# A change to a kernel

A Trainium2 kernel in raw Bass. Each change is traced through the code before it is run; then its result is given, and at the end why.

## The inputs

From the reference program:

~~~python
D_MODEL = 1024
BATCH = 1
SEQ = 256
DEPTH = 2
MEM_LEN = 256
EPS = 1e-6
D_FF = 2816
CONV_WIDTH = 3
CONV_CH = D_MODEL // 2
SWA_HEADS = 8
SWA_KV_HEADS = 2
SWA_HEAD_DIM = 64
WINDOW = 128
MOBA_HEADS = 8
MOBA_KV_HEADS = 4
MOBA_HEAD_DIM = D_MODEL // MOBA_HEADS
MOBA_BLOCK = 256
MOBA_TOPK = 3
MOBA_Q_CHUNK = 16
REL_BUCKETS = 32
REL_MAX_DIST = 128
REL_HEADS = SWA_HEADS
XA_HEADS = 4
XA_HEAD_DIM = 128
XA_W = XA_HEADS * XA_HEAD_DIM
N_EVEN = (DEPTH + 1) // 2
N_ODD = DEPTH // 2
SWA_Q_W = SWA_HEADS * SWA_HEAD_DIM
SWA_KV_W = SWA_KV_HEADS * SWA_HEAD_DIM
EVEN_IN = 3 * CONV_CH + SWA_Q_W + 2 * SWA_KV_W
EVEN_MIX = CONV_CH + SWA_Q_W
MOBA_Q_W = MOBA_HEADS * MOBA_HEAD_DIM
MOBA_KV_W = MOBA_KV_HEADS * MOBA_HEAD_DIM
ODD_IN = MOBA_Q_W + 2 * MOBA_KV_W
DEPTH_2 = 1
CHUNK = 64
D_PLE = 256
D_CONV = 512
CONV_WIDTH_2 = 31
N_HEADS_GLA = 4
D_GLA_K = 256
D_GLA_V = 512
HEAD_K = D_GLA_K // N_HEADS_GLA
HEAD_V = D_GLA_V // N_HEADS_GLA
GATE_RANK = 16
GATE_TAU = 16.0
def setup_inputs(seed=0):
    out = dict(first_inputs(seed))
    for name, value in second_inputs(seed + 1).items():
        if name != "x":
            out[name + "_2"] = value
    return out
def setup_inputs(seed=0):
    import zlib
    import numpy as np
    out = dict(_drawn_inputs(seed))
    spreads = {}
    factors = {'ffn1_norm': 3.516,
     'ev_sinks': 4.247,
     'xa_norm': 8.0,
     'mem_norm': 8.0,
     'ffn2_norm': 5.214,
     'conv_b_2': 3.878,
     'conv_ln_g_2': 3.096,
     'conv_ln_b_2': 8.0,
     'gate_b_2': 3.905,
     'gla_norm_2': 3.432,
     'ffn2_norm_2': 3.567,
     'ple_norm_2': 7.155}
    for name, (base, spread) in spreads.items():
        noise = np.random.default_rng([zlib.crc32(name.encode()), seed]).standard_normal(out[name].shape)
        drawn = base * np.exp(spread * noise) if base else spread * noise
        out[name] = __import__('jax').numpy.asarray(drawn.astype(out[name].dtype))
    for name, factor in factors.items():
        out[name] = (out[name] * factor).astype(out[name].dtype)
    return out
~~~

## The kernel

This version passes the check below. Parts that the changes do not touch are left out, as marked.

~~~python
from contextlib import ExitStack
import numpy as np
import concourse.bass as bass
from concourse import mybir
P = 128
T = 256
NT = T // P
D = 1024
KD = D // P
FF = 2816
UC = 256
NJ = FF // UC
HALF = 1024
SWA_GROUPS = [(0, [0, 1, 2, 3], 128), (0, [4, 5, 6, 7], 128)] + [(1, [h, h + 1], 256) for h in (0, 2, 4, 6)]
MOBA_GROUPS = SWA_GROUPS
XA_GROUPS = [(t, [h, h + 1], 256) for t in range(2) for h in (0, 2)]
# ... lines 17 to 22 stand in the diff
EPS = 1e-6
MASKED = -1e38
# ... lines 25 to 34 left out
VECTORS, COL_OF, _at = [], {}, 0
# ... lines 36 to 41 left out
    COL_OF[_name] = _at
# ... lines 43 to 54 left out
class Counter:
    def __init__(self, eng, sems):
        self.eng, self.sems, self.seen = eng, sems, {n: 0 for n in sems}
    def next(self, name, n=1):
        self.seen[name] += n
        self.eng.wait_ge(self.sems[name], self.seen[name])
    def skip(self, name, n):
        self.seen[name] += n
def build(nc, a, out):
    units = []
    def col_unit(w, c0):
        units.append((COLS, w.rearrange("(k p) f -> p k f", p=P)[:, :, c0:c0 + UC]))
    def row_unit(w, r0):
        units.append((ROWS, w[r0:r0 + UC, :].rearrange("(s p) n -> p s n", p=P)))
# ... lines 69 to 77 left out
    def ffn(gate, up, down):
        ffns.append((len(units), gate, up, down))
        ffn_units(gate, up, down)
# ... lines 81 to 83 left out
    def rows_of(w):
        for r in range(0, w.shape[0], UC):
            row_unit(w, r)
# ... lines 87 to 111 left out
    for c in (1024, 1280, 0, 512, 256, 768, 1536, 1792, 2048, 2304):
        col_unit(w, c)
    for r in (512, 768, 0, 256):
# ... lines 115 to 122 stand in the diff
        in_slot[u % RAW] += 32 if kind == PAIRED else 16
        landed.append(in_slot[u % RAW])
    with ExitStack() as ctx:
# ... lines 126 to 131 left out
        xT_hi = sb("xT_hi", [P, KD, T], F32R)
        xT_lo = sb("xT_lo", [P, KD, T], F32R)
# ... lines 134 to 143 left out
        ident = sb("ident", [P, P])
# ... lines 145 to 152 left out
        bank = ctx.enter_context(nc.psum_tensor("bank", [P, 8, 512], F32))
# ... lines 154 to 190 left out
        g_q, g_k = arena[:, 3200:3712], arena[:, 3712:4224]
# ... lines 192 to 208 left out
        p_out = arena[:, 7168:9216].rearrange("p (t d) -> p t d", t=NT)
        ple_gate = arena[:, 9216:11264].rearrange("p (t d) -> p t d", t=NT)
        def tap_diag(tile, j):
            hi, lo = (memT_hi, memT_lo) if tile == 2 else (yT_hi, yT_lo)
# ... lines 213 to 227 left out
        sem = {n: ctx.enter_context(nc.semaphore(n)) for n in names}
        raw_ready = [ctx.enter_context(nc.semaphore(f"raw_ready{i}")) for i in range(RAW)]
        block = ctx.enter_context(nc.Block())
        def d_bank(t, n):
            return bank[:, 4 + 2 * t + n, :]
        def raw_half(v):
            kind = units[v // 2][0]
            slot = raw[:, (v // 2) % RAW, :]
            hi, lo = w_hi[:, v % SPL, :], w_lo[:, v % SPL, :]
# ... lines 237 to 245 left out
        FFN_HALVES = 2 * 3 * NJ
# ... lines 247 to 249 left out
        def _(sp):
            def load(u, src, i=None):
# ... lines 252 to 258 left out
                elif kind == PAIRED:
                    for h in range(2):
                        dst = raw[:, slot, h * HALF:(h + 1) * HALF].rearrange("p (k c) -> p k c", k=KD)
                        sp.dma_start(dst, src[:, :, h, :]).then_inc(raw_ready[slot], 16)
                    return
                elif kind == ROWS:
                    dst = raw[:, slot, :].rearrange("p (s n) -> p s n", s=2)
                else:
                    dst = raw[:, slot, :].rearrange("p (k f) -> p k f", k=KD)
# ... lines 268 to 270 left out
            while u < len(units):
                if done < len(ffns) and u == ffns[done][0]:
                    _, gate, up, down = ffns[done]
# ... lines 274 to 298 left out
        def _(pool):
# ... lines 300 to 311 left out
            for b in range(32):
                lo, hi = 256 - starts[b + 1], 256 - starts[b]
# ... lines 314 to 329 left out
            for n, m in enumerate((conv_c[:, 0, :], conv_u, conv_c[:, 1, :], conv_u, conv_b[:, 0, :], conv_b[:, 1, :])):
                pool.wait_ge(sem["nat_sb"], 2 + n)
                m = m.rearrange("p (s t) -> p s t", s=2)
                pool.tensor_tensor(m, m, scale_row[:, None, :].to_broadcast([P, 2, T]), ALU.mult)\
                    .then_inc(sem["scaled"], 1)
            pool.wait_ge(sem["max_ready"], 6)
            pool.dma_start(bias[:, :, :].rearrange("p h c -> p (h c)"), bias_dram).then_inc(sem["bias_loaded"], 16)
            pool.wait_ge(sem["half_done"], 2 * ffns[3][0])
# ... lines 338 to 352 left out
            for tile in range(DVE_TILES, 4):
                hi, lo = (memT_hi, memT_lo) if tile == 2 else (yT_hi, yT_lo)
# ... lines 355 to 361 left out
            for n in range(2):
                pool.wait_ge(sem["nat_sb"], NAT_BEFORE_2 + 1 + 2 * n)
                m = glu[:, 2 * n:2 * n + 2, PAD:PAD + T]
                pool.tensor_tensor(m, m, scale_row[:, None, :].to_broadcast([P, 2, T]), ALU.mult)\
                    .then_inc(sem["scaled"], 1)
        N_GLA_CONST = 5 + 2 + 3
        @block.scalar
        def _(act):
            c = Counter(act, sem)
            v_next = [0]
            def split(i=None, v=None):
                v = v_next[0] if v is None else v
                if v >= n_half:
                    return
                slot = (v // 2) % RAW
                if v % 2 == 0:
                    need = landed[v // 2]
                    act.wait_ge(raw_ready[slot], need if i is None else need + 16 * LOOP_HALVES // 2 // RAW * i)
                if v >= SPL:
                    need = v - SPL + 1
                    act.wait_ge(sem["half_done"], need if i is None else need + LOOP_HALVES * i)
                src, hi, _ = raw_half(v)
                act.activation(hi, src, ACT.Copy).then_inc(sem["hi_ready"], 1)
                if i is None:
                    v_next[0] += 1
            def splits(n):
                for _ in range(n):
                    split()
            def mean_square(t, src=x, dst=mean_sq):
                if c.seen["mean_sq"]:
                    act.wait_ge(sem["mean_sq"], c.seen["mean_sq"])
                c.skip("mean_sq", 1)
                act.activation(junk, src[:, t, :], ACT.Square, scale=1.0 / 32,
# ... lines 395 to 402 stand in the diff
                        src = bank[:, 4 + k // 2, (k % 2) * T:(k % 2 + 1) * T]
                    else:
                        c.next("xT_psum")
                        src = bank[:, k, 0:T]
                    last = act.activation(hi[:, k, :], src, ACT.Copy, scale=gain_of(gain, k))
# ... lines 408 to 427 stand in the diff
                act.wait_ge(sem["gate_scaled"], plus(f.j0 + j + 1, 2))
# ... lines 429 to 432 left out
                act.activation(hid_hi[:, 2 * jb:2 * jb + 2, :], hidden[:, jb, :].rearrange("p (s t) -> p s t", s=2),
                               ACT.Copy).then_inc(sem["hidden_hi_ready"], 1)
# ... lines 435 to 446 left out
            def ffn():
                f = Ffn()
                f.v0, f.j0 = 2 * ffns[n_ffn[0]][0], NJ * n_ffn[0]
                assert v_next[0] == f.v0 + LEAD
                n_ffn[0] += 1
                ffn_step(f, 0)
                if n_ffn[0] == 1:
                    memory_norm()
                if n_ffn[0] == 6:
                    y_hi(1, lambda n: (yT_hi[:, 0:2, :], halves(bank[:, 5, :])))
                ffn_step(f, 1)
                with act.Fori(0, LOOPS) as i:
# ... lines 459 to 465 stand in the diff
                act.activation(dst, src, func).then_inc(sem["nat_sb"], 1)
            def evac_nat(n, dst, b, func=ACT.Copy):
                act.wait_ge(sem["half_done"], n)
# ... lines 469 to 471 left out
            def halves(m):
                return m.rearrange("p (s t) -> p s t", s=2)
            def softmax_exp(groups, sinks, scale=1.0, from_psum=False):
                for g, (t, heads, nk) in enumerate(groups):
                    c.next("max_ready")
                    for n in range(len(heads)):
                        m = 4 * g + n
                        dst = prob[:, g, n * nk:(n + 1) * nk]
# ... lines 480 to 493 left out
            def y_hi(n_banks, dst):
                for n in range(n_banks):
                    c.next("out_psum")
                    d, s = dst(n)
                    act.activation(d, s, ACT.Copy).then_inc(sem["y_hi_ready"], 1)
# ... lines 499 to 516 left out
            act.wait_ge(sem["half_done"], v + 6)
            for t in range(NT):
                last = act.activation(swa_v[:, t, :], bank[:, 3, t * P:(t + 1) * P], ACT.Copy,
                                      scale=rstd[:, t:t + 1])
# ... lines 521 to 543 left out
            splits(2)
# ... lines 545 to 551 stand in the diff
                splits(4)
                soft = softmax_exp(XA_GROUPS, False, 128.0 ** -0.5, from_psum=True)
                if kv:
                    mem_kv(4, lambda n: [next(soft) for _ in range(4 if n == 1 else 0)], (0, 1, 2))
                else:
                    for _ in soft:
# ... lines 558 to 564 stand in the diff
                    b = b0 + n % 2 if b0 == 6 else b0 + n
                    if n < 2:
                        evac(v + 2 + 2 * n, mem_k[:, 2 * n:2 * n + 2, :], b, src=halves(bank[:, b, :]))
# ... lines 568 to 585 left out
            for _ in soft:
                pass
# ... lines 588 to 594 stand in the diff
            norm("both")
            for t in range(NT):
                c.next("residual", 2)
# ... lines 598 to 613 left out
            act.activation(e_neg, g_cum, ACT.Exp, scale=-1.0 / 16).then_inc(sem["act_step"], 1)
# ... lines 615 to 617 left out
            act.activation(decay, decay_in, ACT.Exp, scale=1.0 / 16).then_inc(sem["act_step"], 1)
            c.next("act_step")
            for n in range(2):
                evac(v + 8 + 4 * n, glu[:, 2 * n:2 * n + 2, PAD:PAD + T], 1 + 2 * n, src=halves(bank[:, 1 + 2 * n, :]))
                splits(2)
                act.wait_ge(sem["proj_sb"], PROJ_BEFORE_2 + 4 + n)
                m = sig_b[:, 2 * n:2 * n + 2, :]
                act.activation(m, m, ACT.Sigmoid).then_inc(sem["nat_sb"], 1)
# ... lines 626 to 633 left out
            act.activation(k_nat, bank[:, 4, :], ACT.Copy).then_inc(sem["k_nat_ready"], 1)
# ... lines 635 to 648 left out
            for pair in (slice(0, 2), slice(2, 4)):
                c.next("ln_ready")
                for n in range(pair.start, pair.stop):
                    g, b = COL_OF["ln_g_2"] + n, COL_OF["ln_b_2"] + n
                    last = act.activation(conv_acc[:, n, :], centred[:, n, :], ACT.Silu, scale=cols[:, g:g + 1],
                                          bias=cols[:, b:b + 1])
# ... lines 655 to 678 stand in the diff
                mean_square(t)
        @block.vector
        def _(dve):
            c = Counter(dve, sem)
            v_next = [0]
# ... lines 684 to 686 left out
            def split(i=None, v=None):
                v = v_next[0] if v is None else v
                if v >= n_half:
                    return
                dve.wait_ge(sem["hi_ready"], v + 1 if i is None else v + 1 + LOOP_HALVES * i)
                src, hi, lo = raw_half(v)
                dve.tensor_tensor(lo, src, hi.bitcast(F32), ALU.subtract).then_inc(sem["lo_ready"], 1)
                if i is None:
                    v_next[0] += 1
            def splits(n):
                for _ in range(n):
                    split()
# ... lines 699 to 710 left out
            def rstd_of_both():
                c.next("mean_sq", 2)
# ... lines 713 to 720 stand in the diff
                        src = bank[:, 4 + k // 2, (k % 2) * T:(k % 2 + 1) * T]
                    else:
                        c.next("xT_hi_ready")
                        src = bank[:, k, 0:T]
                    last = dve.scalar_tensor_tensor(lo[:, k, :], src, gain_of(gain, k),
# ... lines 726 to 733 stand in the diff
                for t in range(NT):
                    last = dve.tensor_scalar(diag[:, t, :], ident[:, :], rstd[:, t:t + 1], None, ALU.mult)
                last.then_inc(sem["diag_ready"], 1)
            def final_norm():
                dve.wait_ge(sem["gain_loaded"], 16)
                for t in range(NT):
                    for n in range(2):
                        part = slice(n * 512, (n + 1) * 512)
                        dve.scalar_tensor_tensor(x[:, t, part], x[:, t, part], rstd[:, t:t + 1], gain_row[:, part],
                                                 ALU.mult, ALU.mult).then_inc(sem["residual"], 1)
# ... lines 744 to 749 left out
            def scaled(n, dst, b):
# ... lines 751 to 771 stand in the diff
                    scale_copy(4)
                both = scale_row[:, None, :].to_broadcast([P, 2, T])
                dve.wait_ge(sem["half_done"], plus(g_half + 2, LOOP_HALVES))
# ... lines 775 to 778 left out
                dve.wait_ge(sem["half_done"], plus(g_half + 4, LOOP_HALVES))
# ... lines 780 to 798 left out
            def ffn():
                f = Ffn()
                f.v0, f.j0 = 2 * ffns[n_ffn[0]][0], NJ * n_ffn[0]
                n_ffn[0] += 1
                ffn_step(f, 0)
                if n_ffn[0] == 1:
                    memory_norm()
                    for n in range(4):
                        c.next("bias_psum")
                        dve.tensor_copy(bias[:, 2 * n:2 * n + 2, :], halves(bank[:, 4 + n, :]))\
                            .then_inc(sem["bias_ready"], 1)
                if n_ffn[0] == 6:
                    y_lo(1, lambda n: (yT_lo[:, 0:2, :], halves(bank[:, 5, :]), yT_hi[:, 0:2, :]))
                ffn_step(f, 1)
                with dve.Fori(0, LOOPS) as i:
# ... lines 814 to 820 stand in the diff
                for g, (t, heads, nk) in enumerate(groups):
# ... lines 822 to 824 left out
                    if biased:
                        dst = prob[:, g, :].rearrange("p (h k) -> p h k", k=nk)
# ... lines 827 to 859 left out
            def y_lo(n_banks, dst):
                for n in range(n_banks):
                    c.next("y_hi_ready")
                    lo, src, hi = dst(n)
                    dve.tensor_tensor(lo, src, hi.bitcast(F32), ALU.subtract).then_inc(sem["y_lo_ready"], 1)
            def memory_norm():
# ... lines 866 to 873 left out
                link(dve.tensor_tensor(both_gains, cols[:, g:g + KD], bank[:, 7, T:T + KD], ALU.mult), "cols_ready")
                xT_los(COL_OF["mem"], memT_hi, memT_lo, by_bank=True)
# ... lines 876 to 885 stand in the diff
            dve.wait_ge(sem["sinks_loaded"], 16)
# ... lines 887 to 891 left out
            dve.wait_ge(sem["half_done"], v + 6)
            dve.tensor_tensor(swa_k, bank[:, 2, 0:T], scale_row[:, :], ALU.mult).then_inc(sem["proj_sb"], 1)
# ... lines 894 to 897 left out
            def conv(n):
                dve.wait_ge(sem["scaled"], 2 * n + 2)
# ... lines 900 to 930 left out
            for n in range(2):
                dve.wait_ge(sem["scaled"], 5 + n)
                dve.tensor_tensor(conv_y[:, n, :], conv_y[:, n, :], conv_b[:, n, :], ALU.mult)\
                    .then_inc(sem["conv_ready"], 1)
# ... lines 935 to 944 stand in the diff
                    scaled(v + 2 + 2 * n, q_sb[:, 2 * n:2 * n + 2, :], n)
                    splits(2)
                if kv:
                    splits(4)
                for _ in logits(XA_GROUPS, False, 128.0 ** -0.5, False):
                    pass
                for _ in normalise(XA_GROUPS, False):
                    pass
                if kv:
                    splits(2)
                probT_copies(XA_GROUPS, 1)
                y_lo(2, lambda n: (yT_lo[:, 0:4, n * P:(n + 1) * P], bank[:, n, :].rearrange("p (i q) -> p i q", i=4),
# ... lines 957 to 970 stand in the diff
                scaled(v + 2 + 2 * n, q_sb[:, 2 * n:2 * n + 2, :] if n < 4 else k_sb[:, 2 * n - 8:2 * n - 6, :], n)
# ... lines 972 to 991 left out
            y_lo(4, lambda n: (yT_lo[:, 4 * (n % 2):4 * (n % 2) + 4, (n // 2) * P:(n // 2 + 1) * P],
# ... lines 993 to 1012 stand in the diff
            for i in range(2):
                g = COL_OF["gate_b_2"] + i
# ... lines 1015 to 1029 left out
            dve.wait_ge(sem["proj_sb"], P1 + 3)
# ... lines 1031 to 1041 left out
            for n in range(2):
                dve.wait_ge(sem["nat_sb"], NAT_BEFORE_2 + 2 + 2 * n)
                dve.wait_ge(sem["scaled"], 6 + n + 1)
# ... lines 1045 to 1048 left out
            for n in range(DVE_TILES):
                b = COL_OF["conv_b_2"] + n
                dve.tensor_scalar(conv_acc[:, n, :], glu[:, n, 0:T], cols[:, w + n:w + n + 1], cols[:, b:b + 1],
                                  ALU.mult, ALU.add).then_inc(sem["conv_tap"], 1)
            def taps(lo, hi):
                with dve.Fori(lo, hi) as j:
                    for n in range(DVE_TILES):
                        dve.wait_ge(sem["conv_tap"], DVE_TILES * j + (n + 1 - DVE_TILES))
                        dve.scalar_tensor_tensor(conv_acc[:, n, :], glu[:, n, bass.ds(j, T)],
                                                 cols[:, bass.ds(4 * j + w + n, 1)], conv_acc[:, n, :],
                                                 ALU.mult, ALU.add).then_inc(sem["conv_tap"], 1)
# ... lines 1060 to 1063 left out
            for m, b in ((low_mask, 0), (up_mask, 2)):
                for h in range(2):
                    dst = score[:, h, :].rearrange("p (n t) -> p n t", n=4)
# ... lines 1067 to 1108 left out
            for pair in pairs:
                dve.tensor_tensor(centred[:, pair, :], centred[:, pair, :], ln_rstd[:, None, :].to_broadcast([P, 2, T]),
# ... lines 1111 to 1121 stand in the diff
                    part = slice(n * 512, (n + 1) * 512)
                    dve.wait_ge(sem["nat_sb"], NAT_BEFORE_2 + 8 + 2 + 2 * t + n + 1)
                    link(dve.tensor_tensor(ple_gate[:, t, part], ple_gate[:, t, part], p_out[:, t, part], ALU.mult))
                    dve.tensor_tensor(x[:, t, part], x[:, t, part], ple_gate[:, t, part], ALU.add)\
                        .then_inc(sem["residual"], 1)
# ... lines 1127 to 1132 left out
        def _(pe):
            c = Counter(pe, sem)
# ... lines 1135 to 1157 stand in the diff
                        last = products(dst[:, t, :], tuple(m[:, k, t * P:(t + 1) * P] for m in xs), w_cols(v, k),
                                        k == 0, k == KD - 1)
                last.then_inc(sem["half_done"], 1)
# ... lines 1161 to 1169 stand in the diff
                slot = v % SPL
                for t in range(NT):
# ... lines 1172 to 1175 left out
                last.then_inc(sem["half_done"], 2)
            def row_half(v, out_of, ys, tile, start, stop, i=None):
                split_ready(v, i)
                for t in range(NT):
                    for n in range(2):
# ... lines 1181 to 1226 stand in the diff
                    if j == NJ - 1:
                        last_rows(v, HID, 2 * (j % 2))
# ... lines 1229 to 1235 stand in the diff
                if n_ffn[0] == 1:
                    memory_and_vectors()
# ... lines 1238 to 1271 left out
            def memory_and_vectors():
# ... lines 1273 to 1278 left out
                pe.transpose(bank[:, 7, P:N_COLS], col_rows[0:n, 1, :], ident[0:n, 0:n]).then_inc(sem["vectors_psum"], 1)
# ... lines 1280 to 1282 left out
                for k in range(KD):
# ... lines 1284 to 1286 left out
                    if k % 2:
                        last.then_inc(sem["xT_psum"], 1)
# ... lines 1289 to 1303 left out
            pe.wait_ge(sem["first_gains_loaded"], 16)
# ... lines 1305 to 1315 stand in the diff
            natural(take(), bank[:, 3, 0:T].rearrange("p (t f) -> p t f", t=NT), X)
            col_unit(6, X)
# ... lines 1318 to 1334 left out
            for tile in (0, 1):
                row_half(take(), d_bank, Y, tile, False, False)
# ... lines 1337 to 1347 stand in the diff
                    c.next("nat_sb", 2)
                c.next("proj_sb", 2)
                score_groups(XA_GROUPS, lambda h, t: q_sb[:, h, t * P:(t + 1) * P], lambda h, nk: mem_k[:, h, :])
                if kv:
                    for b in (6, 7):
                        nat_unit(b, MEM)
                    c.next("nat_sb", 2)
                transpose_probs(XA_GROUPS)
                values(XA_GROUPS, lambda h, kb: mem_v[:, kb, h * P:(h + 1) * P],
                       lambda h, t: bank[:, t, h * P:(h + 1) * P], (3,))
# ... lines 1358 to 1372 stand in the diff
            c.next("nat_sb", 2)
# ... lines 1374 to 1381 left out
                   lambda h, t: bank[:, 4 + 2 * t + h // 4, (h % 4) * P:(h % 4 + 1) * P], (3, 7))
# ... lines 1383 to 1404 stand in the diff
                last = pe.matmul(bank[:, 7, i * T:(i + 1) * T], rank_w[:, i * P:(i + 1) * P], rank_x[:, :],
# ... lines 1406 to 1417 stand in the diff
            c.next("nat_sb", 4)
# ... lines 1419 to 1492 left out
            for tile in (0, 1):
                row_half(take(), d_bank, Y, tile, False, False)
# ... lines 1495 to 1508 stand in the diff
    from concourse.bass_utils import run_bass_kernel_spmd
# ... lines 1510 to 1519 left out
~~~

## The check

Each version is built for the chip and then run in the instruction-level simulator with its race detector on. The run must end, and the outputs must be finite and agree with the reference within bounds. A version can fail by a data race, a semaphore race, a deadlock, NaN or inf, wrong values, a read of memory that it has not written, or a refusal by the build. The simulator fills memory that was never written with NaN and refuses most reads of bytes that still belong to an earlier tile.

## Change 1, to the kernel above

~~~diff
--- before.py
+++ after.py
@@ -17,6 +17,7 @@
 PROJ_BEFORE_2 = 3 + 2 + 6 + 2
 NAT_BEFORE_2 = 7 + 4 + 2 + 4
 ACC_BEFORE_PLE = 3 * 11
+PLE_FIRST = 4
 RAW = 3
 SPL = 6
 LEAD = SPL - 1
@@ -115,8 +116,12 @@
         row_unit(a["w_out_2"][0], r)
     w = a["ffn2_w_in_2"][0]
     ffn(w[:, 0:FF], w[:, FF:2 * FF], a["ffn2_w_out_2"][0])
+    w = a["ple_w_gate_2"][0]
+    for r in (0, 256):
+        row_unit(w, r)
     rows_of(a["ple_w_proj_2"][0])
-    rows_of(a["ple_w_gate_2"][0])
+    for r in (512, 768):
+        row_unit(w, r)
     n_half = 2 * len(units)
     landed, in_slot = [], [0] * RAW
     for u, (kind, _) in enumerate(units):
@@ -395,8 +400,8 @@
                                accum_out=dst[:, t:t + 1]).then_inc(sem["mean_sq"], 1)
             def gain_of(gain, k):
                 return both_gains[:, k:k + 1] if gain == "both" else cols[:, gain + k:gain + k + 1]
-            def xT_his(gain, hi, by_bank=False):
-                for k in range(KD):
+            def xT_his(gain, hi, by_bank=False, ks=range(KD)):
+                for k in ks:
                     if by_bank:
                         if k % 2 == 0:
                             c.next("xT_psum")
@@ -408,20 +413,23 @@
                     if not by_bank or k % 2:
                         last.then_inc(sem["xT_hi_ready"], 1)
             def norm(gain, loaded=False):
-                if not loaded:
-                    c.next("residual", 2)
+                if loaded:
+                    xT_his(gain, xT_hi)
                     mean_square(0)
-                xT_his(gain, xT_hi)
-                if not loaded:
-                    c.next("residual", 2)
-                else:
-                    mean_square(0)
+                    mean_square(1)
+                    return
+                c.next("residual", 2)
+                mean_square(0)
+                xT_his(gain, xT_hi, ks=range(4))
+                c.next("residual", 2)
                 mean_square(1)
+                xT_his(gain, xT_hi, ks=range(4, KD))
+                split()
             def ffn_step(f, j, i=None):
                 g_half = f.v0 + (4 + 6 * (j - 1) if j else 0)
                 plus = (lambda k, n: k if i is None else k + n * i)
                 jb = j % 2
-                n_splits = 6 if 0 < j < NJ - 1 else (4 if j == 0 else 8)
+                n_splits = 6 if 0 < j < NJ - 1 else (4 if j == 0 else 7)
                 base = g_half + LEAD
                 for n in range(2):
                     split(i, base + n)
@@ -459,7 +467,7 @@
                     ffn_step(f, 2, i)
                     ffn_step(f, 3, i)
                 ffn_step(f, NJ - 1)
-                assert v_next[0] == f.v0 + FFN_HALVES + LEAD
+                assert v_next[0] == f.v0 + FFN_HALVES + LEAD - 1
             def evac(n, dst, b, func=ACT.Copy, src=None):
                 act.wait_ge(sem["half_done"], n)
                 src = bank[:, b, :] if src is None else src
@@ -545,7 +553,7 @@
             for n in range(2):
                 act.wait_ge(sem["conv_ready"], n + 1)
                 act.activation(yT_hi[:, 2 * n:2 * n + 2, :], halves(conv_y[:, n, :]), ACT.Copy).then_inc(sem["y_hi_ready"], 1)
-            splits(8)
+            splits(7)
             def cross(l, kv):
                 norm(COL_OF["xa"] + KD * l)
                 v = v_next[0] - LEAD
@@ -558,7 +566,7 @@
                         pass
                 probT_copies(XA_GROUPS, 0)
                 y_hi(2, lambda n: (yT_hi[:, 0:4, n * P:(n + 1) * P], bank[:, n, :].rearrange("p (i q) -> p i q", i=4)))
-                splits(6 if kv else 4)
+                splits(5 if kv else 3)
             def mem_kv(b0, between, split_after):
                 v = v_next[0] - LEAD
                 for n in range(4):
@@ -588,7 +596,7 @@
             probT_copies(MOBA_GROUPS, 0)
             y_hi(4, lambda n: (yT_hi[:, 4 * (n % 2):4 * (n % 2) + 4, (n // 2) * P:(n // 2 + 1) * P],
                                bank[:, 4 + n, :].rearrange("p (i q) -> p i q", i=4)))
-            splits(10)
+            splits(9)
             cross(1, False)
             norm(COL_OF["ffn2"] + KD)
             ffn()
@@ -655,24 +663,24 @@
                 last.then_inc(sem["act_step"], 1)
                 c.next("act_step")
                 act.activation(yT_hi[:, pair, :], conv_acc[:, pair, :], ACT.Copy).then_inc(sem["y_hi_ready"], 1)
-            splits(5)
+            splits(4)
             act.dma_start(p_in[:, :, :], a["p_2"][0, 0].rearrange("(t p) c -> p t c", p=P)).then_inc(sem["p_loaded"], 16)
             norm(COL_OF["ffn2_2"])
             ffn()
             norm(COL_OF["ple_2"])
             v = v_next[0] - LEAD
-            act.wait_ge(sem["half_done"], v + 2)
+            splits(10)
+            act.wait_ge(sem["half_done"], v + 2 + PLE_FIRST)
             for t in range(NT):
-                act.activation(p_out[:, t, :], bank[:, 2 * t:2 * t + 2, :].rearrange("p a c -> p (a c)"), ACT.Copy)\
+                act.activation(p_out[:, t, :], bank[:, 4 + 2 * t:6 + 2 * t, :].rearrange("p a c -> p (a c)"), ACT.Copy)\
                     .then_inc(sem["nat_sb"], 1)
-            splits(10)
             for t in range(NT):
                 for n in range(2):
                     if t == 1 and n == 1:
                         act.wait_ge(sem["half_done"], n_half)
                     else:
                         act.wait_ge(sem["acc_ready"], ACC_BEFORE_PLE + 2 * t + n + 1)
-                    act.activation(ple_gate[:, t, n * 512:(n + 1) * 512], d_bank(t, n), ACT.Sigmoid,
+                    act.activation(ple_gate[:, t, n * 512:(n + 1) * 512], bank[:, 2 * t + n, :], ACT.Sigmoid,
                                    scale=rstd[:, t:t + 1]).then_inc(sem["nat_sb"], 1)
             for t in range(NT):
                 c.next("residual", 2)
@@ -713,8 +721,8 @@
                 rsqrt(rstd, mean_sq, small[:, 4:6], small[:, 6:8])
             def gain_of(gain, k):
                 return both_gains[:, k:k + 1] if gain == "both" else cols[:, gain + k:gain + k + 1]
-            def xT_los(gain, hi, lo, by_bank=False):
-                for k in range(KD):
+            def xT_los(gain, hi, lo, by_bank=False, ks=range(KD)):
+                for k in ks:
                     if by_bank:
                         if k % 2 == 0:
                             c.next("xT_hi_ready")
@@ -726,8 +734,15 @@
                                                     hi[:, k, :].bitcast(F32), ALU.mult, ALU.subtract)
                     if not by_bank or k % 2:
                         last.then_inc(sem["xT_lo_ready"], 1)
-            def norm(gain):
-                xT_los(gain, xT_hi, xT_lo)
+            def norm(gain, loaded=False, scale=None, n_done=None):
+                if loaded:
+                    xT_los(gain, xT_hi, xT_lo)
+                else:
+                    xT_los(gain, xT_hi, xT_lo, ks=range(4))
+                    dve.wait_ge(sem["half_done"], n_done)
+                    residual_part(1, 1, scale)
+                    xT_los(gain, xT_hi, xT_lo, ks=range(4, KD))
+                    split()
                 rstd_of_both()
                 if gain == "both":
                     final_norm()
@@ -751,21 +766,19 @@
                 dve.wait_ge(sem["half_done"], n)
                 dve.tensor_tensor(dst, halves(bank[:, b, :]), scale_row[:, None, :].to_broadcast([P, 2, T]), ALU.mult)\
                     .then_inc(sem["proj_sb"], 1)
-            def add_residual(scale, n_done):
-                for t in range(NT):
-                    for n in range(2):
-                        if t == 1 and n == 1:
-                            dve.wait_ge(sem["half_done"], n_done)
-                        else:
-                            c.next("acc_ready")
-                        part = x[:, t, n * 512:(n + 1) * 512]
-                        dve.scalar_tensor_tensor(part, d_bank(t, n), scale, part, ALU.mult, ALU.add)\
-                            .then_inc(sem["residual"], 1)
+            def residual_part(t, n, scale):
+                part = x[:, t, n * 512:(n + 1) * 512]
+                dve.scalar_tensor_tensor(part, d_bank(t, n), scale, part, ALU.mult, ALU.add)\
+                    .then_inc(sem["residual"], 1)
+            def add_residual(scale):
+                for t, n in ((0, 0), (0, 1), (1, 0)):
+                    c.next("acc_ready")
+                    residual_part(t, n, scale)
             def ffn_step(f, j, i=None):
                 g_half = f.v0 + (4 + 6 * (j - 1) if j else 0)
                 plus = (lambda k, n: k if i is None else k + n * i)
                 jb = j % 2
-                n_splits = 6 if 0 < j < NJ - 1 else (4 if j == 0 else 8)
+                n_splits = 6 if 0 < j < NJ - 1 else (4 if j == 0 else 7)
                 base = g_half + LEAD
                 if j == 0:
                     split(i, base)
@@ -814,7 +827,8 @@
                     ffn_step(f, 2, i)
                     ffn_step(f, 3, i)
                 ffn_step(f, NJ - 1)
-                add_residual(0.5, f.v0 + FFN_HALVES)
+                add_residual(0.5)
+                return f.v0 + FFN_HALVES
             def halves(m):
                 return m.rearrange("p (s t) -> p s t", s=2)
             def logits(groups, sinks, scale, biased):
@@ -876,10 +890,10 @@
             dve.wait_ge(sem["first_gains_psum"], 1)
             link(dve.tensor_copy(cols[:, 0:16], bank[:, 7, 256:272]), "cols_ready")
             splits(2)
-            norm(COL_OF["ffn1"])
+            norm(COL_OF["ffn1"], loaded=True)
             splits(LEAD - 2)
-            ffn()
-            norm(COL_OF["mix"])
+            end = ffn()
+            norm(COL_OF["mix"], scale=0.5, n_done=end)
             v = v_next[0] - LEAD
             for n in range(2):
                 link(dve.memset(conv_v[:, n, 0:2], 0.0))
@@ -935,10 +949,11 @@
             split()
             y_lo(2, lambda n: (yT_lo[:, 2 * n:2 * n + 2, :], halves(conv_y[:, n, :]), yT_hi[:, 2 * n:2 * n + 2, :]))
             v = v_next[0] - LEAD
-            splits(9)
-            add_residual(1.0, v + 9)
-            def cross(l, kv):
-                norm(COL_OF["xa"] + KD * l)
+            splits(8)
+            add_residual(1.0)
+            end = v + 9
+            def cross(l, kv, end):
+                norm(COL_OF["xa"] + KD * l, scale=1.0, n_done=end)
                 v = v_next[0] - LEAD
                 scale_copy(7)
                 for n in range(2):
@@ -957,14 +972,15 @@
                                    yT_hi[:, 0:4, n * P:(n + 1) * P]))
                 v = v_next[0] - LEAD
                 rest = 6 if kv else 4
-                splits(rest)
-                add_residual(1.0, v + rest)
-            cross(0, True)
-            norm(COL_OF["ffn2"])
-            ffn()
-            norm(COL_OF["ffn1"] + KD)
-            ffn()
-            norm(COL_OF["mix"] + KD)
+                splits(rest - 1)
+                add_residual(1.0)
+                return v + rest
+            end = cross(0, True, end)
+            norm(COL_OF["ffn2"], scale=1.0, n_done=end)
+            end = ffn()
+            norm(COL_OF["ffn1"] + KD, scale=0.5, n_done=end)
+            end = ffn()
+            norm(COL_OF["mix"] + KD, scale=0.5, n_done=end)
             v = v_next[0] - LEAD
             scale_copy(7)
             for n in range(6):
@@ -993,20 +1009,20 @@
                                bank[:, 4 + n, :].rearrange("p (i q) -> p i q", i=4),
                                yT_hi[:, 4 * (n % 2):4 * (n % 2) + 4, (n // 2) * P:(n // 2 + 1) * P]))
             v = v_next[0] - LEAD
-            splits(10)
-            add_residual(1.0, v + 10)
-            cross(1, False)
-            norm(COL_OF["ffn2"] + KD)
-            ffn()
-            norm("both")
-            ffn()
-            norm(COL_OF["mix_2"])
+            splits(9)
+            add_residual(1.0)
+            end = cross(1, False, v + 10)
+            norm(COL_OF["ffn2"] + KD, scale=1.0, n_done=end)
+            end = ffn()
+            norm("both", scale=0.5, n_done=end)
+            end = ffn()
+            norm(COL_OF["mix_2"], scale=0.5, n_done=end)
             v = v_next[0] - LEAD
             scale_copy(7)
             dve.wait_ge(sem["half_done"], v + 2)
             dve.tensor_tensor(rank_x[:, :], bank[:, 0, 0:T], scale_row[:, :], ALU.mult).then_inc(sem["proj_sb"], 1)
             splits(2)
-            scaled(v + 4, halves(g_q), 5)
+            scaled(v + 4, halves(g_q), 1)
             link(dve.memset(glu[:, :, 0:PAD], 0.0))
             dve.wait_ge(sem["gla_const"], N_GLA_CONST)
             c.next("rank_psum")
@@ -1111,11 +1127,11 @@
                                   ALU.mult).then_inc(sem["ln_ready"], 1)
             split()
             y_lo(2, lambda n: (yT_lo[:, pairs[n], :], conv_acc[:, pairs[n], :], yT_hi[:, pairs[n], :]))
-            splits(5)
-            add_residual(1.0, v + 8)
-            norm(COL_OF["ffn2_2"])
-            ffn()
-            norm(COL_OF["ple_2"])
+            splits(4)
+            add_residual(1.0)
+            norm(COL_OF["ffn2_2"], scale=1.0, n_done=v + 8)
+            end = ffn()
+            norm(COL_OF["ple_2"], scale=0.5, n_done=end)
             splits(10)
             for t in range(NT):
                 for n in range(2):
@@ -1135,23 +1151,42 @@
             v_next = [0]
             def split_ready(v, i):
                 pe.wait_ge(sem["lo_ready"], v + 1 if i is None else v + 1 + LOOP_HALVES * i)
-            def products(dst, lhs, rhs, start, stop):
+            def products(dst, lhs, rhs, start, stop, shared=False):
                 for n, (l, r) in enumerate(((0, 0), (0, 1), (1, 0))):
-                    last = pe.matmul(dst, lhs[l], rhs[r], start=start and n == 0, stop=stop and n == 2)
+                    last = pe.matmul(dst, lhs[l], rhs[r], start=start and n == 0, stop=stop and n == 2,
+                                     skip_group_check=shared)
                 return last
             def w_cols(v, k, n=P):
                 return tuple(m[:, v % SPL, k * n:(k + 1) * n] for m in (w_hi, w_lo))
             def xk(xs, k):
                 return tuple(m[:, k, :] for m in xs)
             X, Y, MEM, HID = (xT_hi, xT_lo), (yT_hi, yT_lo), (memT_hi, memT_lo), (hid_hi, hid_lo)
-            def transposed(v, dst, xs, i=None, first=False):
+            def opening(parts, before_last=None, loaded=False):
+                for n, (v, dst, start) in enumerate(parts):
+                    split_ready(v, None)
+                    if n == 2 and not loaded:
+                        rest_of_x()
+                    for k in range(4):
+                        if n == 0:
+                            c.next("xT_lo_ready")
+                        products(dst, w_cols(v, k), xk(X, k), start and k == 0, False, shared=True)
+                for n, (v, dst, _) in enumerate(parts):
+                    if n == len(parts) - 1 and before_last is not None:
+                        before_last()
+                    for k in range(4, KD):
+                        if n == 0:
+                            c.next("xT_lo_ready")
+                        last = products(dst, w_cols(v, k), xk(X, k), False, k == KD - 1, shared=True)
+                    last.then_inc(sem["half_done"], 1)
+            def two_units(before_last=None):
+                opening([(take(), bank[:, n // 2, (n % 2) * T:(n % 2 + 1) * T], n % 2 == 0) for n in range(4)],
+                        before_last)
+            def transposed(v, dst, xs, i=None):
                 split_ready(v, i)
                 for k in range(KD):
-                    if first:
-                        c.next("xT_lo_ready")
                     last = products(dst, w_cols(v, k), xk(xs, k), k == 0, k == KD - 1)
                 last.then_inc(sem["half_done"], 1)
-            def natural(v, dst, xs, first=False):
+            def natural(v, dst, xs):
                 split_ready(v, None)
                 for t in range(NT):
                     for k in range(KD):
@@ -1161,9 +1196,9 @@
             def take():
                 v_next[0] += 1
                 return v_next[0] - 1
-            def col_unit(b, xs, first=False):
+            def col_unit(b, xs):
                 for f in range(2):
-                    transposed(take(), bank[:, b, f * T:(f + 1) * T], xs, first=first and f == 0)
+                    transposed(take(), bank[:, b, f * T:(f + 1) * T], xs)
             def nat_unit(b, xs):
                 v = take()
                 split_ready(take(), None)
@@ -1181,46 +1216,63 @@
                         last = products(out_of(t, n), tuple(m[:, tile, t * P:(t + 1) * P] for m in ys),
                                         w_cols(v, n, 512), start, stop)
                 last.then_inc(sem["half_done"], 1)
-            def last_rows(v, ys, tile):
+            def x_transposes(t, ks):
+                for k in ks:
+                    last = pe.transpose(bank[:, k, t * P:(t + 1) * P], x[:, t, k * P:(k + 1) * P], ident[:, :])
+                    if t == 1:
+                        last.then_inc(sem["xT_psum"], 1)
+            def rest_of_x():
+                c.next("residual")
+                x_transposes(0, (7,))
+                x_transposes(1, range(4, 8))
+            def last_rows(v, ys, tile, out_of=d_bank, final=False):
                 split_ready(v + 1, None)
-                for t in range(NT):
-                    for n in range(2):
-                        for s in range(2):
-                            last = products(d_bank(t, n), tuple(m[:, tile + s, t * P:(t + 1) * P] for m in ys),
-                                            w_cols(v + s, n, 512), False, s == 1)
-                            if t == 1 and n == 1:
-                                last.then_inc(sem["half_done"], 1)
-                        if not (t == 1 and n == 1):
-                            last.then_inc(sem["acc_ready"], 1)
+                def group(t, n, ss):
+                    for s in ss:
+                        last = products(out_of(t, n), tuple(m[:, tile + s, t * P:(t + 1) * P] for m in ys),
+                                        w_cols(v + s, n, 512), False, s == 1)
+                        if t == 1 and n == 1:
+                            last.then_inc(sem["half_done"], 1)
+                    if 1 in ss and not (t == 1 and n == 1):
+                        last.then_inc(sem["acc_ready"], 1)
+                group(0, 0, (0, 1))
+                group(0, 1, (0, 1))
+                if final:
+                    group(1, 0, (0, 1))
+                    group(1, 1, (0, 1))
+                    return
+                c.next("residual")
+                x_transposes(0, range(4))
+                group(1, 0, (0, 1))
+                c.next("residual")
+                x_transposes(0, (4, 5))
+                group(1, 1, (0,))
+                c.next("residual")
+                x_transposes(0, (6,))
+                x_transposes(1, range(4))
+                group(1, 1, (1,))
             def row_units(n_tiles, ys):
                 for tile in range(n_tiles - 2):
                     row_half(take(), d_bank, ys, tile, tile == 0, False)
                 last_rows(take(), ys, n_tiles - 2)
                 take()
-            def norm(loaded=False):
-                for t, ks in ((0, range(4)), (0, (4, 5)), (0, (6,)), (1, range(4)), (0, (7,)), (1, range(4, 8))):
-                    if not loaded and ks[0] in (0, 4, 6, 7) and (t, ks[0]) not in ((1, 0), (1, 4)):
-                        c.next("residual")
-                    for k in ks:
-                        last = pe.transpose(bank[:, k, t * P:(t + 1) * P], x[:, t, k * P:(k + 1) * P], ident[:, :])
-                        if t == 1:
-                            last.then_inc(sem["xT_psum"], 1)
             def scale_broadcast(b):
                 c.next("diag_ready")
                 pe.matmul(bank[:, b, 0:T], unit_sq[:, :], diag[:, :, :].rearrange("p t i -> p (t i)"), start=True,
                           stop=True).then_inc(sem["scale_psum"], 1)
             n_ffn = [0]
-            def ffn(late=False, first_up=None):
+            def ffn(late=False, first_up=None, loaded=False):
                 v0, j0 = 2 * ffns[n_ffn[0]][0], NJ * n_ffn[0]
                 n_ffn[0] += 1
                 assert v_next[0] == v0
+                def gate_up_dst(j, n):
+                    return bank[:, 2 * (j % 2) + n // 2, (n % 2) * T:(n % 2 + 1) * T]
                 def gate_up(j, i=None):
-                    v = v0 + (4 + 6 * (j - 1) if j else 0)
+                    v = v0 + 4 + 6 * (j - 1)
                     for n in range(4):
-                        if (j == 0 and n == 3 and not late) or (j == 1 and n == 1 and late):
+                        if j == 1 and n == 1 and late:
                             scale_broadcast(4)
-                        dst = bank[:, 2 * (j % 2) + n // 2, (n % 2) * T:(n % 2 + 1) * T]
-                        transposed(v + n, dst, X, i, first=j == 0 and n == 0)
+                        transposed(v + n, gate_up_dst(j, n), X, i)
                 def down(j, v, i=None):
                     ready = j0 + j + 1
                     pe.wait_ge(sem["hidden_lo_ready"], ready if i is None else ready + 2 * i)
@@ -1229,7 +1281,8 @@
                         return
                     for s in range(2):
                         row_half(v + s, d_bank, HID, 2 * (j % 2) + s, j == 0 and s == 0, False, i)
-                gate_up(0)
+                opening([(v0 + n, gate_up_dst(0, n), n % 2 == 0) for n in range(4)],
+                        None if late else lambda: scale_broadcast(4), loaded)
                 if first_up is not None:
                     first_up()
                 gate_up(1)
@@ -1305,11 +1358,10 @@
             pe.transpose(bank[:, 7, 256:272], col_rows[0:16, 0, :], ident[0:16, 0:16]).then_inc(sem["first_gains_psum"], 1)
             c.next("cols_ready")
             pe.wait_ge(sem["x_loaded"], 16)
-            norm(loaded=True)
-            ffn()
-            norm()
-            col_unit(0, X, first=True)
-            col_unit(1, X)
+            for t in range(NT):
+                x_transposes(t, range(KD))
+            ffn(loaded=True)
+            two_units()
             v = take()
             transposed(v, bank[:, 2, 0:T], X)
             scale_broadcast(5)
@@ -1337,11 +1389,7 @@
             last_rows(take(), Y, 2)
             take()
             def cross(kv):
-                norm()
-                col_unit(0, X, first=True)
-                transposed(take(), bank[:, 1, 0:T], X)
-                scale_broadcast(7)
-                transposed(take(), bank[:, 1, T:2 * T], X)
+                two_units(lambda: scale_broadcast(7))
                 if kv:
                     for b in (4, 5):
                         col_unit(b, MEM)
@@ -1358,15 +1406,11 @@
                 c.next("y_lo_ready", 2)
                 row_units(4, Y)
             cross(True)
-            norm()
             ffn()
-            norm()
             ffn()
-            norm()
-            for b in range(6):
-                col_unit(b, X, first=b == 0)
-                if b == 1:
-                    scale_broadcast(7)
+            two_units(lambda: scale_broadcast(7))
+            for b in range(2, 6):
+                col_unit(b, X)
             for b in (6, 7):
                 nat_unit(b, X)
             c.next("proj_sb", 6)
@@ -1383,22 +1427,32 @@
             c.next("y_lo_ready", 4)
             row_units(8, Y)
             cross(False)
-            norm()
             ffn()
-            norm()
             c.skip("residual", 4)
             ffn(late=True)
-            norm()
-            for half in range(2):
-                v = take()
-                split_ready(v, None)
-                for k in range(4 * half, 4 * half + 4):
-                    c.next("xT_lo_ready")
-                    last = products(bank[:, 0, 0:T], w_cols(v, k % 4), xk(X, k), k == 0, k == KD - 1)
+            rank_v = (take(), take())
+            q_v = (take(), take())
+            def rank_half(n, first_wait):
+                split_ready(rank_v[n], None)
+                for k in range(4 * n, 4 * n + 4):
+                    if first_wait:
+                        c.next("xT_lo_ready")
+                    last = products(bank[:, 0, 0:T], w_cols(rank_v[n], k % 4), xk(X, k), k == 0, k == KD - 1)
                 last.then_inc(sem["half_done"], 1)
-            transposed(take(), bank[:, 5, 0:T], X)
+            def q_part(n, ks):
+                split_ready(q_v[n], None)
+                for k in ks:
+                    last = products(bank[:, 1, n * T:(n + 1) * T], w_cols(q_v[n], k), xk(X, k), n == 0 and k == 0,
+                                    k == KD - 1, shared=True)
+                return last
+            rank_half(0, True)
+            q_part(0, range(4))
+            rest_of_x()
+            q_part(1, range(4))
+            rank_half(1, True)
+            q_part(0, range(4, KD)).then_inc(sem["half_done"], 1)
             scale_broadcast(7)
-            transposed(take(), bank[:, 5, T:2 * T], X)
+            q_part(1, range(4, KD)).then_inc(sem["half_done"], 1)
             c.next("proj_sb")
             pe.wait_ge(sem["rank_loaded"], 16)
             for i in range(2):
@@ -1406,12 +1460,13 @@
                                  start=True, stop=True)
             last.then_inc(sem["rank_psum"], 1)
             col_unit(6, X)
+            c.next("proj_sb")
             for b in (1, 2, 3, 4):
                 col_unit(b, X)
             c.next("decays")
             nat_unit(7, X)
             nat_unit(0, X)
-            c.next("proj_sb", 4)
+            c.next("proj_sb", 3)
             c.next("nat_sb", 4)
             nat_unit(1, X)
             nat_unit(2, X)
@@ -1495,14 +1550,28 @@
             c.next("y_lo_ready")
             last_rows(take(), Y, 2)
             take()
-            norm()
             ffn(first_up=transpose_p)
-            norm()
+            def gate_bank(t, n):
+                return bank[:, 2 * t + n, :]
+            for tile in range(4):
+                v = take()
+                split_ready(v, None)
+                for t in range(NT):
+                    for n in range(2):
+                        if tile == 0:
+                            c.next("xT_lo_ready")
+                        last = products(gate_bank(t, n), tuple(m[:, tile, t * P:(t + 1) * P] for m in X),
+                                        w_cols(v, n, 512), tile == 0, False)
+                last.then_inc(sem["half_done"], 1)
+                if tile == 1:
+                    rest_of_x()
             c.next("xT_lo_ready", 4)
             for tile in range(2):
-                row_half(take(), lambda t, n: bank[:, 2 * t + n, :], Y, tile, tile == 0, tile == 1)
-            c.next("xT_lo_ready", 4)
-            row_units(KD, X)
+                row_half(take(), d_bank, Y, tile, tile == 0, tile == 1)
+            for tile in (4, 5):
+                row_half(take(), gate_bank, X, tile, False, False)
+            last_rows(take(), X, 6, gate_bank, final=True)
+            take()
             assert v_next[0] == n_half
 def kernel(**inputs):
     import concourse.bacc as bacc
~~~

### Trace

1. Hunks in diff order.
- Constant `PLE_FIRST = 4`.
- PLE weight units reordered: gate rows 0, 256, then proj, then gate rows 512, 768.
- ACT: `xT_his` takes `ks`; `norm` is split in two halves with one `split()` at its end; the last FFN step does 7 splits, not 8; the assert becomes `LEAD - 1`; the splits before each norm drop by one; the PLE evacuations swap banks 0-3 and 4-7.
- DVE: `xT_los` takes `ks`; `norm` does residual part (1,1) between its halves, then one `split()`; `add_residual` does three parts only; `g_q` moves to bank 1.
- PE: `opening`, `two_units`, `x_transposes` and `rest_of_x` are new; `last_rows` interleaves transposes; `norm` is removed; rank/q and PLE are rewritten; `c.next("proj_sb")` moves.

2. Split accounting. Let `end` be the half count when a block finishes. ACT and DVE now stop at `v_next = end + 4`, and the split in `norm` brings it to `end + 5`, so `v = v_next[0] - LEAD` is still `end`. In the FFN, 4 + 9*6 + 7 = 65 splits, against `FFN_HALVES` = 66, which matches the new assert. Cross: ACT 5/3 and DVE `rest - 1` = 5/3 agree. The first norm is `loaded` and splits nothing; the DVE's 2 + 3 = 5 fits `LEAD`. The counts close.

3. Can the split in `norm` overwrite a live slot? It handles half `end + 4`, slot `(end - 2) % 6`, and waits `half_done >= end - 1`. In `last_rows`, half `end - 2` is the s = 0 operand. Its increment is attached to the s = 0 products of group (1,1), the last use, and the tensor engine page says matmuls complete in program order. It closes. `opening` needs halves `end` to `end + 3` in its first phase; all four were split before `norm`.

4. PSUM in `last_rows`. `d_bank(t, n)` is bank 4 + 2t + n. After residual 1 (x[:, 0, 0:512]) the transposes k = 0..3 go to banks 0-3. After residual 2, k = 4, 5 go to banks 4, 5, whose sums have just been read. After residual 3, k = 6 goes to bank 6, and t = 1 k = 0..3 goes to banks 0-3. Only bank 7 is still accumulating, and no transpose enters it there. `rest_of_x` waits for residual 4 before touching bank 7. The banks close.

5. Shared banks in `opening`. Parts 0 and 1 share bank 0, with start only on part 0's first matmul. The Trainium skill's PSUM page states that a first-flag matmul clears the bits of the whole bank over the written quadrants, and that a later unflagged matmul overwrites where the bit is clear. Part 1 therefore overwrites the transposed x remains, then accumulates. Parts 2 and 3 do the same in bank 1. Writing bank 0 waits for `xT_lo_ready` of k = 0, which follows both engines' reads of that bank. Bank 1 is first written after k = 0..3 are all ready. It closes.

6. The ordinary handshake for one norm, with R the residual count before it. DVE gives R+1, R+2, R+3 in `add_residual`. PE consumes three `c.next("residual")` in `last_rows`. ACT takes R+2, then converts k = 0..3 as PE's four `xT_psum` arrive. DVE does `xT_los` 0..3, waits `half_done >= n_done`, and gives R+4. PE, in `opening` at n == 2, runs `rest_of_x`, whose `c.next("residual")` waits for R+4. This completes, and each ordinary norm consumes four on PE.

7. Does the "both" norm keep this count? On DVE, `norm("both", scale=0.5, n_done=end)` continues after `rstd_of_both()` into `final_norm()`, whose loops over t and n add four more to `residual`: R+5 to R+8. PE accounts for them with `c.skip("residual", 4)`. Previously the sequence was `ffn()`, `norm()`, `c.skip("residual", 4)`, `ffn(late=True)`, so all four ordinary waits came before the skip. The new sequence is:
~~~python
            ffn()
            c.skip("residual", 4)
            ffn(late=True)
~~~
The fourth wait now sits in `rest_of_x`, called from `opening` inside `ffn(late=True)`, after the skip.

8. The numbers. After the preceding `ffn()`, its `last_rows` has brought PE's `seen` to R+3. `skip` does `self.seen[name] += n`, giving R+7. `rest_of_x` then runs `c.next("residual")`, so `seen` is R+8 and PE executes `wait_ge(residual, R+8)`. `late` does not bypass it: `loaded` is False, so `if n == 2 and not loaded` holds. At that moment DVE can supply R+4 from `residual_part(1, 1, scale)`.

9. Could R+5 to R+8 arrive without PE? DVE must first finish `xT_los(..., ks=range(4, KD))`, which for k = 4 runs `c.next("xT_hi_ready")`. ACT supplies that in `xT_his(gain, xT_hi, ks=range(4, KD))` after `c.next("xT_psum")`. The fifth `xT_psum` of this norm comes only from `x_transposes(1, range(4, 8))`, inside `rest_of_x`, behind PE's wait. The circle is PE waits for DVE's `final_norm`, DVE for ACT, ACT for PE. The printed residual increments are in `residual_part` and `final_norm`; ACT only waits on that semaphore in the printed lines.

10. Is an earlier excess possible that would lift the semaphore? Every earlier norm gives four and PE takes four, starting at zero since the loaded norm uses none. No surplus exists, so the block occurs on every schedule.

11. Remaining places. PLE: unit order gate 0-3 (4 halves), proj (2), gate 4-7 (4) matches PE's takes, and `half_done >= v + 2 + 4` covers proj. The sigmoid reads banks 0-3, as `gate_bank` writes them. The q move to bank 1 is matched by `scaled(v + 4, halves(g_q), 1)`, and the added `c.next("proj_sb")` precedes `col_unit(1, X)`. Nothing fails earlier there.

12. Weighing. Slot and bank checks close, while the moved wait behind `c.skip("residual", 4)` forms a cycle among PE, DVE and ACT that no schedule avoids. The forecast is a deadlock at the norm with both gains.

Verdict before the run: it deadlocks (chance of passing: 3 in 100).

### Result

The version deadlocked.

~~~text
DeadlockException: Deadlock detected!
simulate(): machine quiescent with 56 timeline(s) still parked — deadlock:
  core 0 I-10308: parked on SemWait { wait: SyncWait { sync_type: semaphore, id: 129, ant_name: Some("residual"), wait_mode: sem_ge_imm, wait_value: Some(36), wait_reg: None }, receive_overhead_ns: 29 }
  core 0 I-1032
~~~

## Trying a fix

Steps 7 to 9 found this fault: seven ordinary norms give R = 28, so the parked wait on `residual` for 36 is R+8. The message is cut. The repair must count the four `final_norm` increments after the wait in `rest_of_x` and before the next `last_rows`.

~~~diff
--- before.py
+++ after.py
@@ -1284,4 +1284,6 @@
                 opening([(v0 + n, gate_up_dst(0, n), n % 2 == 0) for n in range(4)],
                         None if late else lambda: scale_broadcast(4), loaded)
+                if late:
+                    c.skip("residual", 4)
                 if first_up is not None:
                     first_up()
@@ -1429,5 +1431,4 @@
             cross(False)
             ffn()
-            c.skip("residual", 4)
             ffn(late=True)
             rank_v = (take(), take())
~~~

PE now waits for 32 in `rest_of_x`, which `residual_part(1, 1, scale)` supplies, and counts to 36 before `last_rows` waits for 37. That breaks the circle and keeps later counts as they were. The late `scale_broadcast(4)` still follows all reads of bank 4. The remaining risk lies in code not yet reached: the rank and q interleaving, bank 1 reuse and the PLE banks. Their printed counts close, so a pass is likely. Chance of passing: 85 in 100.

The patched version passed the check.

The patched version passed in the simulator, which bears out the cause and the later counts; it was not run on a chip. The patch cures the fault: it corrects the count, adds no wait and gives up no overlap or part of the change. The skip could equally stand after `gate_up(1)`, since the next `residual` wait on PE is in `last_rows`. The bank moves and the PLE order passed only together with everything else.

## Why change 1 failed

The rule that decides the case comes from the code: a wait must not need increments that its own engine's later instructions enable. In the earlier kernel `norm()` made all four `residual` waits before the skip, which protected these lines. A chip would hang as well; the Trainium skill's page on debugging hangs lists unsatisfiable semaphore waits as a cause.

The trace in hindsight. The forecast was right, and steps 7 to 9 decided it.

Step 5 is false in "Part 1 therefore overwrites the transposed x remains". In bank 0 the transposes fill columns 0 to 255, which part 0 overwrites; part 1 writes columns 256 to 511. Its conclusion about the shared start flag is unaffected.

The parked value confirms the count of step 10. The patched version keeps the split counts, shared banks and PLE order of steps 2 to 6 and 11, and it passed with them in the simulator. Step 9 is false in "The printed residual increments are in `residual_part` and `final_norm`": the DVE's PLE tail also increments `residual`, after `dve.tensor_tensor(x[:, t, part], x[:, t, part], ple_gate[:, t, part], ALU.add)`. That tail comes after `norm("both")` in the DVE's order, so it cannot lift the parked wait, and the circle stands.

To carry over. When a change moves a counted wait, recheck each manual skip of that semaphore: compute the value the moved wait now asks for, and ask whether its producer can reach it before the waiting engine goes on.
